# A change to a kernel

A Trainium2 kernel in raw Bass. Each change is traced through the code before it is run; then its result is given, and at the end why.

## The inputs

From the reference program:

~~~python
D_MODEL = 1024
BATCH = 1
SEQ = 512
DEPTH = 1
HEAD_DIM = 64
ROPE_THETA = 10000.0
Q_BLOCK = 128
A_HEADS = 8
A_WIDTH = A_HEADS * HEAD_DIM
A_KV_RANK = 128
A_IDX_HEADS = 4
A_IDX_DIM = 64
A_TOPK_MAX = 256
B_HEADS = 8
B_GROUPS = 2
B_REP = B_HEADS // B_GROUPS
B_WIDTH = B_HEADS * HEAD_DIM
B_KV_WIDTH = B_GROUPS * HEAD_DIM
B_CMP_STRIDE = 16
B_CMP_LEN = 2 * B_CMP_STRIDE
B_CMP_HIDDEN = 256
B_SLC_LEN = 64
B_SLC_TOP = 16
B_WINDOW = 512
D_FF = 2816
MIX_IN_WIDTH = (A_WIDTH + A_KV_RANK + A_IDX_HEADS * A_IDX_DIM + A_IDX_DIM + A_IDX_HEADS
                + B_WIDTH + 6 * B_KV_WIDTH + 3 * B_HEADS + 2 * D_MODEL)
N_MOD = 9
ALPHA = (2.0 * DEPTH) ** 0.25
BETA = (8.0 * DEPTH) ** -0.25
LN_EPS = 1e-5
NEG = -1e30
FORCE_BONUS = 1e4
kernel_name = "hybrid_dsa_nsa_macaron_deepnorm_adaln"
_drawn_inputs = setup_inputs
def setup_inputs(seed: int = 0) -> dict:
    key = jax.random.key(seed)
    ks = jax.random.split(key, 32)
    L = DEPTH
    def w(k, shape, fan_in, scale=1.0):
        return jax.random.normal(k, (L,) + shape, jnp.float32) * (scale * fan_in ** -0.5)
    def gain(k, n):
        return 1.0 + 0.02 * jax.random.normal(k, (L, n), jnp.float32)
    def bias(k, shape):
        return 0.02 * jax.random.normal(k, (L,) + shape, jnp.float32)
    D = D_MODEL
    return {
        "x": jax.random.normal(ks[0], (BATCH, SEQ, D), jnp.float32),
        "c": jax.random.normal(ks[1], (BATCH, D), jnp.float32),
        "w_ada": w(ks[2], (D, N_MOD * D), D),
        "b_ada": bias(ks[3], (N_MOD * D,)),
        "ffn1_w_in": w(ks[4], (D, 2 * D_FF), D),
        "ffn1_w_out": w(ks[5], (D_FF, D), D_FF, BETA),
        "ln1_g": gain(ks[6], D),
        "ln1_b": bias(ks[7], (D,)),
        "w_mix_in": w(ks[8], (D, MIX_IN_WIDTH), D),
        "kv_norm_g": gain(ks[9], A_KV_RANK),
        "w_kv_up": w(ks[10], (A_KV_RANK, 2 * HEAD_DIM), A_KV_RANK),
        "cmp_pe_k": 0.1 * jax.random.normal(ks[11], (L, B_CMP_LEN, HEAD_DIM), jnp.float32),
        "cmp_w1_k": w(ks[12], (B_CMP_LEN * HEAD_DIM, B_CMP_HIDDEN), B_CMP_LEN * HEAD_DIM),
        "cmp_w2_k": w(ks[13], (B_CMP_HIDDEN, HEAD_DIM), B_CMP_HIDDEN),
        "cmp_pe_v": 0.1 * jax.random.normal(ks[14], (L, B_CMP_LEN, HEAD_DIM), jnp.float32),
        "cmp_w1_v": w(ks[15], (B_CMP_LEN * HEAD_DIM, B_CMP_HIDDEN), B_CMP_LEN * HEAD_DIM),
        "cmp_w2_v": w(ks[16], (B_CMP_HIDDEN, HEAD_DIM), B_CMP_HIDDEN),
        "w_br_a": w(ks[17], (A_WIDTH, D), A_WIDTH),
        "w_br_b": w(ks[18], (B_WIDTH, D), B_WIDTH),
        "w_mix_out": w(ks[19], (D, D), D, BETA),
        "ln2_g": gain(ks[20], D),
        "ln2_b": bias(ks[21], (D,)),
        "ffn2_w_in": w(ks[22], (D, 2 * D_FF), D),
        "ffn2_w_out": w(ks[23], (D_FF, D), D_FF, BETA),
        "ln3_g": gain(ks[24], D),
        "ln3_b": bias(ks[25], (D,)),
    }
def setup_inputs(seed=0):
    import zlib
    import numpy as np
    out = dict(_drawn_inputs(seed))
    spreads = {}
    factors = {'b_ada': 4.503,
     'ln1_g': 2.684,
     'ln1_b': 2.769,
     'kv_norm_g': 8.0,
     'cmp_pe_k': 8.0,
     'cmp_w1_k': 3.404,
     'cmp_w2_k': 3.312,
     'cmp_pe_v': 8.0,
     'ln2_g': 7.89,
     'ln2_b': 7.405,
     'ln3_g': 8.082,
     'ln3_b': 8.003}
    for name, (base, spread) in spreads.items():
        noise = np.random.default_rng([zlib.crc32(name.encode()), seed]).standard_normal(out[name].shape)
        drawn = base * np.exp(spread * noise) if base else spread * noise
        out[name] = __import__('jax').numpy.asarray(drawn.astype(out[name].dtype))
    for name, factor in factors.items():
        out[name] = (out[name] * factor).astype(out[name].dtype)
    return out
~~~

## The kernel

This version passes the check below. Parts that the changes do not touch are left out, as marked.

~~~python
from contextlib import ExitStack
import concourse.bass as bass
from concourse import mybir
F32 = mybir.dt.float32
F32R = mybir.dt.float32r
BF16 = mybir.dt.bfloat16
ACT = mybir.ActivationFunctionType
ALU = mybir.AluOpType
AX = mybir.AxisListType.X
P = 128
S = 512
D = 1024
DC = D // P
FF = 2816
FC = FF // P
HD = 64
QB = S // P
NH = 8
HC = NH * HD // P
NI = 4
TOPK = S // 4
ALPHA = 2.0 ** 0.25
EPS = 1e-5
NEG = -1e30
TAKEN = -3e38
NMOD = 9
NADA = NMOD * DC
NC = 31
CW = 32
CL2 = 16
UW = DC * P
OUT_UNITS = 3
FFN_UNITS = 2 * FC + OUT_UNITS * DC
MIX0 = FFN_UNITS
N_ROPE = 12
N_MIX = 18
N_GATE = 2 * DC
G0 = MIX0 + N_MIX
BR0 = G0 + N_GATE
MO0 = BR0 + DC
FFN2 = MO0 + DC
UNITS = FFN2 + FFN_UNITS
RAW = 4
SPLIT = 2
CREDIT = 2
ADA_FIRST = 2 * DC
ADA_LATE = ADA_FIRST + 2 * FC
ADA_RING = 2
TURN_LAG, VALUE_LAG, SUM_LAG, CUT_LAG = 4, 6, 7, 8
ADA_WITH = [[ADA_LATE + 2 * c, ADA_LATE + 2 * c + 1] if c < 4 else [ADA_LATE + 4 + c] for c in range(DC)]
V_BADA, V_LN, V_KVG = 0, NADA, NADA + 6 * DC
V_N = V_KVG + 1
C_ID, C_CAUSAL, C_CMP, C_VALID = 0, P, 2 * P, 2 * P + QB * CW
C_N = C_VALID + QB
M_W2K, M_W2V, M_WK, M_WV, M_PEK, M_PEV = 0, 256, 384, 512, 576, 608
M_N = 640
def batch(q):
    return max(1, S // (P * (q + 1)))
def schedule():
    items = []
    for q in range(QB):
        items += [("a", q, h) for h in range(0, NH, batch(q))]
        items.append(("c", q, 0))
        for g in range(2):
            items += [(kind, q, h) for kind in "sw" for h in range(4 * g, 4 * g + 4, batch(q))]
    return items
def decoder_layer(nc, x_t, c_row, w_ada_t, vecs, consts, rope_tab, small_w, cmp_w1, stream, out):
# ... lines 68 to 70 left out
    for i, (kind, q, h) in enumerate(items):
# ... lines 72 to 83 left out
    with ctx:
        def sb(name, shape, dt=F32, stack=ctx):
            return stack.enter_context(nc.sbuf_tensor(name, shape, dt))
        def sem(name):
            return ctx.enter_context(nc.semaphore(name))
# ... lines 89 to 92 left out
        tmp = [sb(f"tmp{i}", [P, S]) for i in range(8)]
        vec = sb("vec", [P, V_N])
        con = sb("con", [P, C_N])
        smw = sb("smw", [P, M_N])
        mod = sb("mod", [P, NADA])
        aff = sb("aff", [P, 12, DC])
        ones_d = sb("ones_d", [P, P])
        ones_r = sb("ones_r", [P, P])
        eps = sb("eps", [P, 1])
        warm = sb("warm", [P, 1])
        ident_b = sb("ident_b", [P, P], BF16)
        causal_b = sb("causal_b", [P, P], BF16)
        wi = sb("wi", [P, QB, NI])
        gb = sb("gb", [P, QB, 3 * NH])
        kcmp = sb("kcmp", [P, 2, CW])
        vbd = sb("vbd", [P, 2, 4 * HD])
        sums = sb("sums", [P, QB, 4, NH])
        fac = sb("fac", [P, 4, NH])
        nmax = sb("nmax", [P, 4, 4])
        nmax_c = sb("nmax_c", [P, NH])
        ub = [tmp[0], tmp[1], tmp[6], tmp[7]]
        pause = sb("pause", [P, 1])
        max8 = sb("max8", [P, 3, 8])
        with ExitStack() as use_u:
            u_hi = sb("u_hi", [P, DC, S], F32R, use_u)
            u_lo = sb("u_lo", [P, DC, S], F32R, use_u)
        y_hi = [sb(f"y_hi{m}", [P, HC, S], F32R) for m in range(2)]
        y_lo = [sb(f"y_lo{m}", [P, HC, S], F32R) for m in range(2)]
        k_a = tmp[4]
        probs = [tmp[i] for i in (0, 1, 2, 5, 7)]
        y_part, y_sum = tmp[3], tmp[4]
        probs_t_hi, probs_t_lo = w_hi, w_lo
        cmp_s = tmp[6][:, :NH * CW].rearrange("p (h c) -> p h c", h=NH)
        cmp_t = tmp[6][:, NH * CW:]
        with ExitStack() as use_start:
            ada_first = sb("ada_first", [P, ADA_FIRST, D], F32, use_start)
        with ExitStack() as use_ffn:
            h_hi = sb("h_hi", [P, FC, S], F32R, use_ffn)
            h_lo = sb("h_lo", [P, FC, S], F32R, use_ffn)
            ada = [sb(f"ada{i}", [P, D], F32, use_ffn) for i in range(ADA_RING)]
            c_act = sb("c_act", [P, D], F32, use_ffn)
        with ExitStack() as mixers:
            with ExitStack() as use_rope:
                roped = sb("roped", [P, N_ROPE, S], F32, use_rope)
            v_s = sb("v_s", [P, QB * 2, 2, HD], F32R, mixers)
# ... lines 138 to 146 left out
        with ExitStack() as early:
            ki2 = sb("ki2", [P, S], F32, early)
            small = sb("small", [P, S], F32, early)
            kvl = sb("kvl", [P, S], F32, early)
            kvsq = sb("kvsq", [P, S], F32, early)
            kc = sb("kc", [P, S], F32, early)
            vc = sb("vc", [P, S], F32, early)
            vs_t = sb("vs_t", [P, S], F32, early)
            vw_t = sb("vw_t", [P, S], F32, early)
            cmp_in = [sb(f"cmp_in{t}", [P, CL2, 2, NC], F32, early) for t in range(2)]
            hid_k = sb("hid_k", [P, 2, 2, CW], F32, early)
            hid_v = sb("hid_v", [P, 2, 2, 4, CW], F32, early)
            cs_tab = sb("cs_tab", [P, 2, S], F32, early)
            acc = [sb(f"acc{q}", [P, P * (q + 1)], F32, early) for q in range(1, QB)]
        k_hi = sb("k_hi", [P, 5, S], F32R)
        k_lo = sb("k_lo", [P, 5, S], F32R)
        q_cut = [sb(f"q_cut{m}", [P, NH, P], F32R) for m in range(2)]
        bank = [ctx.enter_context(nc.psum_tensor(f"bank{i}", [P, S], F32)) for i in range(8)]
        ident = con[:, C_ID:C_ID + P]
        causal = con[:, C_CAUSAL:C_CAUSAL + P]
        cmp_mask = con[:, C_CMP:C_VALID].rearrange("p (q c) -> p q c", q=QB)
        cos, sin = cs_tab[:, 0, :], cs_tab[:, 1, :]
        w2k = smw[:, M_W2K:M_W2V].rearrange("p (a b) -> p a b", a=2)
        w2v = smw[:, M_W2V:M_WK].rearrange("p (a b) -> p a b", a=2)
        pe_tab = [smw[:, o:o + 32].rearrange("p (a l) -> p a l", a=2) for o in (M_PEK, M_PEV)]
        c_loaded, vec_loaded, con_loaded = sem("c_loaded"), sem("vec_loaded"), sem("con_loaded")
        rope_loaded, w1_loaded = sem("rope_loaded"), sem("w1_loaded")
        raw_loaded = [sem(f"raw_loaded{i}") for i in range(RAW)]
        chunk_loaded = [sem(f"chunk_loaded{k}") for k in range(DC)]
        ada_loaded = [sem(f"ada_loaded{i}") for i in range(ADA_RING)]
        hi_ready, lo_ready = sem("hi_ready"), sem("lo_ready")
        units_done = sem("units_done")
        consts_ready = sem("consts_ready")
# ... lines 180 to 196 left out
        s_done, max_done, exp_done = sem("s_done"), sem("max_done"), sem("exp_done")
        fac_ready, scaled = sem("fac_ready"), sem("scaled")
        t_done, t_hi_done, t_read, pv_done = sem("t_done"), sem("t_hi_done"), sem("t_read"), sem("pv_done")
# ... lines 200 to 202 left out
        v_cut, q_hi_done, q_ready = sem("v_cut"), sem("q_hi_done"), sem("q_ready")
# ... lines 204 to 212 left out
        def query_pieces(m, q):
            pieces = []
            for r in range(2):
                rows = slice(r * HD, (r + 1) * HD)
                src = roped[rows, (2, 8)[m]:(2, 8)[m] + 4, q * P:(q + 1) * P]
                heads = slice(r, NH, 2) if m == 0 else slice(r * 4, r * 4 + 4)
                other = slice((1 - r) * HD, (2 - r) * HD)
                pieces.append((src, q_cut[m][rows, heads, :], q_cut[m][other, heads, :]))
            return pieces
        def pair_heads(tile, q, t):
            heads = max(2, batch(q))
            apart = S if batch(q) == 1 else P * (q + 1)
            return tile[:, :heads * apart].rearrange("p (h k) -> p h k", h=heads)[:, :, t * P:(t + 1) * P]
        def branch_gate(kind, q, h, heads):
            at = NH * "csw".index(kind) + h
            return gb[:, q, at:at + heads]
        def y_cut(tile, r):
            q, x = r // 4, r % 2
            return tile[r % 4 // 2][:, 2 * x:2 * x + 2, q * P:(q + 1) * P]
# ... lines 232 to 234 left out
            def load_unit(slot, u):
                src = stream[bass.ts(u, 1), :, :].rearrange("a p n -> (a p) n")
                sp.dma_start(raw[slot][:, :], src).then_inc(raw_loaded[slot], 16)
            def load_ada(slot, b):
                src = w_ada_t[bass.ts(b, 1), :, :].rearrange("a p n -> (a p) n")
                sp.dma_start(ada[slot][:, :], src).then_inc(ada_loaded[slot], 16)
            def units(first, count, with_ada=False):
                with sp.Fori(0, count // RAW) as it:
                    for k in range(RAW):
                        sp.wait_ge(lo_ready, it * RAW + (first + k - RAW + 1))
                        load_unit((first + k) % RAW, it * RAW + (first + k))
                        if with_ada:
                            sp.wait_ge(ada_done, it * RAW + (ADA_FIRST + k - ADA_RING + 1))
                            load_ada(k % ADA_RING, it * RAW + (ADA_FIRST + k))
# ... lines 249 to 287 left out
        def _(pool):
            nc.gpsimd.memset(ones_d[:, :], 1.0 / D).then_inc(consts_ready, 1)
            nc.gpsimd.memset(ones_r[:, :], 1.0 / P).then_inc(consts_ready, 1)
            nc.gpsimd.memset(warm[:, :], 1.0).then_inc(consts_ready, 1)
            nc.gpsimd.memset(eps[:, :], EPS).then_inc(consts_ready, 1)
            nc.gpsimd.memset(vbd[:, :, :], 0.0).then_inc(consts_ready, 1)
            nc.gpsimd.memset(kcmp[:, :, :], 0.0).then_inc(consts_ready, 1)
            pool.wait_ge(con_loaded, 32)
            nc.gpsimd.tensor_copy(ident_b[:, :], ident).then_inc(consts_ready, 1)
            nc.gpsimd.tensor_copy(causal_b[:, :], causal).then_inc(consts_ready, 1)
            def centre(p):
                pool.wait_ge(mean_ready, p + 1)
                for k in range(DC):
                    nc.gpsimd.tensor_tensor(xa[:, k, :], xa[:, k, :], tmp[2][:, :], ALU.subtract).then_inc(centred, 1)
            centre(0)
            pool.wait_ge(units_done, MIX0 + CREDIT)
            nc.gpsimd.memset(hid_k[:, :, :, :], 0.0).then_inc(consts_ready, 1)
            nc.gpsimd.memset(hid_v[:, :, :, :, :], 0.0).then_inc(consts_ready, 1)
            pool.wait_ge(rope_done, N_ROPE + 2)
            for first in (2, 8):
                q = roped[:, first:first + 4, :]
                nc.gpsimd.tensor_scalar(q, q, HD ** -0.5, 0.0, ALU.mult, ALU.add).then_inc(q_scaled, 1)
            def queries_lo(m, q):
                for r, (src, hi, lo) in enumerate(query_pieces(m, q)):
                    pool.wait_ge(q_hi_done, 4 * q + 2 * m + r + 1)
                    nc.gpsimd.tensor_tensor(lo, src, hi.bitcast(F32), ALU.subtract).then_inc(q_ready, 1)
                    pool.wait_ge(q_ready, 4 * q + 2 * m + r + 1)
            pool.wait_ge(q_scaled, 2)
            for m in range(2):
                queries_lo(m, 0)
            for n, (j, src, rows, to) in enumerate(key_pieces):
                pool.wait_ge(k_hi_done, len(key_pieces))
                nc.gpsimd.tensor_tensor(k_lo[to, j, :], src, k_hi[rows, j, :].bitcast(F32), ALU.subtract)\
                    .then_inc(k_ready, 1)
                pool.wait_ge(k_ready, n + 1)
            for i, (kind, q, h) in enumerate(items):
                heads = NH if kind == "c" else batch(q)
                width = CW if kind == "c" else P * (q + 1)
                p = probs[i % 5][:, :heads * width].rearrange("p (h k) -> p h k", h=heads)
                pool.wait_ge(fac_ready, i + 1)
                if heads == 1 and kind != "a":
                    nc.gpsimd.tensor_scalar(p, p, fac[:, i % 4, :1], branch_gate(kind, q, h, 1), ALU.mult, ALU.mult)\
                        .then_inc(scaled, 1)
                else:
                    nc.gpsimd.tensor_tensor(p, p, fac[:, i % 4, :heads].unsqueeze(2).to_broadcast([P, heads, width]),
                                            ALU.mult).then_inc(scaled, 1)
                if q + 1 < QB and i in (last_a[q], last_b[q]):
                    pool.wait_ge(scaled, i + 1)
                    queries_lo(int(i == last_b[q]), q + 1)
            centre(1)
            centre(2)
        @block.tensor
        def _(pe):
            def unit(u, slot, groups):
                pe.wait_ge(lo_ready, u + 1)
                at = 0
                for psum, x_hi, x_lo, chunks, first, last in groups:
                    for n, k in enumerate(chunks):
                        w = slice(at * P, (at + 1) * P)
                        one, end = first and n == 0, last and n == len(chunks) - 1
                        nc.tensor.matmul(psum, w_hi[slot][:, w], x_hi[:, k, :], start=one, stop=False)
                        nc.tensor.matmul(psum, w_hi[slot][:, w], x_lo[:, k, :], start=False, stop=False)
                        mm = nc.tensor.matmul(psum, w_lo[slot][:, w], x_hi[:, k, :], start=False, stop=end)
                        at += 1
                mm.then_inc(units_done, 1)
            def first_pair(u, psums, ready, count, x_hi=u_hi, x_lo=u_lo):
                pe.wait_ge(lo_ready, u + 2)
                for k in range(DC):
                    pe.wait_ge(ready, count + k + 1)
                    w = slice(k * P, (k + 1) * P)
                    for i, psum in enumerate(psums):
                        slot = (u + i) % SPLIT
                        nc.tensor.matmul(psum, w_hi[slot][:, w], x_hi[:, k, :], start=k == 0, stop=False)
                        nc.tensor.matmul(psum, w_hi[slot][:, w], x_lo[:, k, :], start=False, stop=False)
                        mm = nc.tensor.matmul(psum, w_lo[slot][:, w], x_hi[:, k, :], start=False, stop=k == DC - 1)
                        if k == DC - 1:
                            mm.then_inc(units_done, 1)
            def ffn(f, u0, phase):
                def hidden(j, u, jj):
                    pe.wait_ge(silu_done, j + 1)
                    unit(u, 0, [(bank[2 * jj][:, :], u_hi, u_lo, range(DC), True, True)])
                    pe.wait_ge(hmul_done, j + 1)
                    unit(u + 1, 1, [(bank[2 * jj + 1][:, :], u_hi, u_lo, range(DC), True, True)])
# ... lines 371 to 374 left out
                with pe.Fori(0, FC // 2 - 1) as it:
                    for jj in range(2):
                        hidden(it * 2 + (FC * f + 2 + jj), it * 4 + (u0 + 4 + 2 * jj), jj)
                def output(it, cc, last=False):
                    pe.wait_ge(z_done, it * 2 + (2 * DC * f + cc + 1))
                    for n in range(OUT_UNITS):
                        ks = range(8 * n, min(8 * n + 8, FC))
                        u = it * (2 * OUT_UNITS) + (u0 + 2 * FC + cc * OUT_UNITS + n)
                        pe.wait_ge(h_ready, FC * f + ks[-1] + 1)
                        if last and n == OUT_UNITS - 1:
                            stats(phase, "sums")
                        unit(u, (cc * OUT_UNITS + n) % SPLIT,
                             [(bank[4 + cc][:, :], h_hi, h_lo, ks, n == 0, n == OUT_UNITS - 1)])
# ... lines 388 to 416 left out
            pe.wait_ge(mix_evac, CREDIT + 2)
            nc.tensor.matmul(bank[2][:, :], ones_r[:, :], kvsq[:, :], start=True, stop=True).then_inc(ms_done, 1)
            for q in range(QB):
                tr = nc.tensor.transpose(bank[3][:, q * P:(q + 1) * P], small[:, q * P:(q + 1) * P], ident)
            tr.then_inc(small_turned, 1)
            def gate_chunk(b, c):
                u = G0 + b
                if c == 0:
                    pe.wait_ge(gate_done, b + 1)
                    pe.wait_ge(lo_ready, u + 1)
                slot, w = u % SPLIT, slice(c * P, (c + 1) * P)
                nc.tensor.matmul(bank[6 + b % 2][:, :], w_hi[slot][:, w], u_hi[:, c, :], start=c == 0, stop=False)
                nc.tensor.matmul(bank[6 + b % 2][:, :], w_hi[slot][:, w], u_lo[:, c, :], start=False, stop=False)
                mm = nc.tensor.matmul(bank[6 + b % 2][:, :], w_lo[slot][:, w], u_hi[:, c, :], start=False, stop=c == DC - 1)
                if c == DC - 1:
                    mm.then_inc(units_done, 1)
            def hidden_layer(t, chunk):
                pe.wait_ge(cmp_in_ready, 4 * (t + 1))
                for hc in range(2):
                    for l in range(CL2):
                        mm = nc.tensor.matmul(bank[t][:, hc * 64:hc * 64 + 2 * NC], w1[:, t, l, hc * P:(hc + 1) * P],
                                              cmp_in[t][:, l, :, :].rearrange("p g i -> p (g i)"),
                                              start=l == 0, stop=l == CL2 - 1)
                        if l % 4 == 3:
                            gate_chunk(chunk // DC, chunk % DC)
                            chunk += 1
                mm.then_inc(hid_done, 1)
# ... lines 444 to 459 left out
            pe.wait_ge(hid_ready, 2 + 16)
            nc.tensor.matmul(bank[0][:, :], smw[:, M_WK:M_WV], kvl[:, :], start=True, stop=True).then_inc(kv_done, 1)
            for t in range(QB):
                mm = nc.tensor.matmul(bank[1][:, t * HD:(t + 1) * HD], kvl[:, t * P:(t + 1) * P],
# ... lines 464 to 467 left out
            for n, src in enumerate((vs_t, vw_t)):
                for t in range(QB):
                    tr = nc.tensor.transpose(bank[2 + n][:, t * P:(t + 1) * P], src[:, t * P:(t + 1) * P], ident)
                tr.then_inc(v_turned, 1)
            pe.wait_ge(relu_done, (QB - 1) * NI)
            for hc in range(2):
# ... lines 474 to 486 left out
            def scores(i):
                kind, q, h = items[i]
                keys = P * (q + 1)
                if i >= 3:
                    pe.wait_ge(exp_done, i - 2)
                ps = bank[i % 3]
                if kind == "c":
                    heads = ps[:, :NH * CW].rearrange("p (g c i) -> p c g i", g=2, c=NH // 2)
                    for c in range(NH // 2):
                        mm = nc.tensor.matmul(heads[:, c, :, :], roped[:, 8 + c, q * P:(q + 1) * P],
                                              kcmp[:, :, :].rearrange("p g i -> p (g i)"), start=True, stop=True)
                    mm.then_inc(s_done, 1)
# ... lines 499 to 501 left out
                for hh in range(h, h + batch(q)):
                    to = ps[:, (hh - h) * keys:(hh - h + 1) * keys]
                    j = 0 if kind == "a" else (1 if kind == "s" else 3) + hh // 4
                    query = q_cut[int(kind != "a")][:, hh, :]
                    nc.tensor.matmul(to, query, k_hi[:, j, :keys], start=True, stop=False)
                    nc.tensor.matmul(to, query, k_lo[:, j, :keys], start=False, stop=False)
                    if kind == "a" and q:
                        pe.wait_ge(mask_ready, q)
                        mm = nc.tensor.matmul(to, ident_b[:, :], mask_a[q - 1][:, :], start=False, stop=True)
                    else:
                        mm = nc.tensor.matmul(to[:, keys - P:], ident_b[:, :], causal_b[:, :], start=False, stop=True)
                mm.then_inc(s_done, 1)
            def turns(i):
                kind, q, h = items[i]
                if i >= 2:
                    pe.wait_ge(t_read, i - 1)
                pe.wait_ge(scaled, i + 1)
                for t in range(2 if kind == "c" else batch(q) * (q + 1)):
                    tr = nc.tensor.transpose(bank[3 + i % 2][:, t * P:(t + 1) * P], probs[i % 5][:, t * P:(t + 1) * P], ident)
                tr.then_inc(t_done, 1)
            def values(u):
                r, its = pairs[u]
                kind, q, h = items[its[0]]
                pe.wait_ge(t_read, its[-1] + 1)
                first, last = u == 0 or pairs[u - 1][0] != r, its[-1] == result_end[r]
                if first and r >= 3:
                    pe.wait_ge(y_summed, r - 2)
                ps = bank[5 + r % 3]
                heads = max(2, batch(q))
                to = ps[:, h % 4 * P:(h % 4 + heads) * P].rearrange("p (h k) -> p h k", h=heads)
                if kind == "w" and last:
                    for x in range(4):
                        nc.tensor.matmul(ps[:HD, x * P:(x + 1) * P], vbd[:, h // 4, x * HD:(x + 1) * HD],
                                         cmp_t[:, h // 4 * P:(h // 4 + 1) * P], start=False, stop=False)
                for t in range(q + 1):
                    v = v_a[:, t, :, :] if kind == "a" else (v_s if kind == "s" else v_w)[:, 2 * t + h // 4, :, :]
                    v = v.rearrange("p a d -> p (a d)")
                    for n, part in enumerate((probs_t_hi, probs_t_lo)):
                        mm = nc.tensor.matmul(to, v, pair_heads(part[u % 2], q, t), start=first and t == 0 and n == 0,
                                              stop=last and t == q and n == 1)
                mm.then_inc(pv_done, 1)
            pe.wait_ge(k_ready, len(key_pieces))
# ... lines 544 to 576 left out
        def _(act):
            def copy(to, of, scale=1.0):
                return nc.scalar.activation(to, of, ACT.Copy, scale=scale)
            def hi_at(base, it, per, n):
                u = base + n
                act.wait_ge(raw_loaded[u % RAW], it * (16 * per // RAW) + 16 * (u // RAW + 1))
                act.wait_ge(units_done, it * per + (u + 1))
                copy(w_hi[u % SPLIT][:, :], raw[u % RAW][:, :]).then_inc(hi_ready, 1)
            def unit_hi(u):
                if u < UNITS:
                    act.wait_ge(raw_loaded[u % RAW], 16 * (u // RAW + 1))
                    act.wait_ge(units_done, u + 1)
                    copy(w_hi[u % SPLIT][:, :], raw[u % RAW][:, :]).then_inc(hi_ready, 1)
            def inputs(p, ready):
                def hi(k):
                    act.wait_ge(ub_ready, p * DC + k + 1)
                    copy(u_hi[:, k, :], ub[k % 4][:, :]).then_inc(uh_ready, 1)
# ... lines 594 to 605 left out
            def squares(z0, u0, per, residual):
                for c in range(DC):
                    late = per - 1 if c == DC - 1 else per
                    scale, shift = residual(c)
                    nc.scalar.activation(xa[:, c, :], xa[:, c, :], ACT.Identity, scale=scale, bias=shift)\
                        .then_inc(xa_ready, 1)
                    for n in range(late):
                        unit_hi(u0 + c * per + n + 2)
                    act.wait_ge(z_done, CREDIT + z0 + c + 1)
                    if c >= 2:
                        act.wait_ge(added_done, z0 // DC * (DC - 1) + c - 1)
                    nc.scalar.activation(tmp[6 + c % 2][:, :], xa[:, c, :], ACT.Square).then_inc(sq_done, 1)
            def norm(p, next_unit):
                unit_hi(next_unit)
                act.wait_ge(stats_done, 2 * p + 1)
                copy(tmp[2][:, :], bank[6][:, :]).then_inc(mean_ready, 1)
                nc.scalar.activation(tmp[3][:, :], bank[6][:, :], ACT.Square).then_inc(mean2_ready, 1)
                nc.scalar.activation(warm[:, :], warm[:, :], ACT.Sqrt)
                act.wait_ge(var_ready, p + 1)
                nc.scalar.activation(tmp[3][:, :], tmp[3][:, :], ACT.Sqrt).then_inc(std_ready, 1)
            def ffn(f, u0, residual):
                with act.Fori(0, FC // 2) as it:
                    for jj in range(2):
                        j = it * 2 + (FC * f + jj)
                        hi_at(u0, it, 4, 2 * jj + 2)
                        act.wait_ge(units_done, it * 4 + (u0 + 2 * jj + 1 + CREDIT))
                        nc.scalar.activation(tmp[jj][:, :], bank[2 * jj][:, :], ACT.Silu).then_inc(silu_done, 1)
                        hi_at(u0, it, 4, 2 * jj + 3)
                        act.wait_ge(hmul_done, j + (CREDIT + 1))
                        act.wait_ge(consts_ready, 1)
                        copy(h_hi[:, bass.ts(it * 2 + jj, 1), :], tmp[2 + jj][:, :].unsqueeze(1)).then_inc(hh_done, 1)
                squares(2 * DC * f, u0 + 2 * FC, OUT_UNITS, residual)
            act.sem_inc(silu_done, CREDIT)
# ... lines 639 to 647 left out
            def swap(to, of, rows):
                for r in range(0, rows, 64):
                    copy(to[r:r + 32, :], of[r + 32:r + 64, :])
                    last = copy(to[r + 32:r + 64, :], of[r:r + 32, :])
                return last
# ... lines 653 to 683 left out
            copy(wi[:, :, :], turned[:, :, HD:HD + NI], scale=NI ** -0.5).then_inc(small_read, 1)
            nc.scalar.activation(gb[:, :, :], turned[:, :, HD + NI:HD + NI + 3 * NH], ACT.Sigmoid).then_inc(small_read, 1)
            def gate(b):
                act.wait_ge(units_done, G0 + b + 1 + CREDIT)
                nc.scalar.activation(gates[:, b, :], bank[6 + b % 2][:, :], ACT.Sigmoid).then_inc(gate_done, 1)
            act.wait_ge(consts_ready, 10)
            def hidden(t):
                act.wait_ge(hid_done, t + 1)
                for hc in range(2):
                    hid = bank[t][:, hc * 64:hc * 64 + 2 * NC].rearrange("p (g i) -> p g i", g=2)
                    if t == 0:
                        nc.scalar.activation(hid_k[:, hc, :, 0:NC], hid, ACT.Silu).then_inc(hid_ready, 1)
                    else:
                        for g in range(2):
                            for r in range(4):
                                nc.scalar.activation(hid_v[:, hc, g, r, 0:NC], hid[:, g, :], ACT.Silu)\
                                    .then_inc(hid_ready, 1)
# ... lines 701 to 728 left out
            for g in range(2):
                rows = slice(g * HD, (g + 1) * HD)
                copy(kcmp[rows, g, :], bank[4][rows, g * CW:(g + 1) * CW]).then_inc(cmp_read, 1)
            act.wait_ge(cmp_done, 2)
            for g in range(2):
                for r in range(4):
                    copy(vbd[r * CW:(r + 1) * CW, g, r * HD:(r + 1) * HD],
                         bank[5][r * CW:(r + 1) * CW, g * HD:(g + 1) * HD]).then_inc(cmp_read, 1)
            def queries_hi(m, q):
                for src, hi, _ in query_pieces(m, q):
                    copy(hi, src).then_inc(q_hi_done, 1)
            def keys_hi(pieces):
                for j, src, rows, to in pieces:
                    copy(k_hi[to, j, :], src).then_inc(k_hi_done, 1)
            beside = [lambda: keys_hi(key_pieces[1:5]), lambda: keys_hi(key_pieces[5:]),
                      lambda: queries_hi(0, 0), lambda: queries_hi(1, 0)]
            for b in range(4):
                unit_hi(G0 + b + 6)
                gate(b + 4)
                if b == 2:
                    act.wait_ge(q_scaled, 2)
                if b == 3:
                    act.wait_ge(rope_done, N_ROPE + 4)
                    keys_hi(key_pieces[:1])
                beside[b]()
            for b in range(8, N_GATE - 2):
                unit_hi(G0 + b + 2)
                gate(b)
            def exps(i):
                kind, q, h = items[i]
                act.wait_ge(max_done, i + 1)
                if i >= 5:
                    act.wait_ge(t_done, i - 4)
                if kind == "c":
                    nc.scalar.activation(probs[i % 5][:, :NH * CW], tmp[6][:, :NH * CW], ACT.Exp).then_inc(exp_done, 1)
                else:
                    keys = P * (q + 1)
                    for b in range(batch(q)):
                        col = slice(b * keys, (b + 1) * keys)
                        last = nc.scalar.activation(probs[i % 5][:, col], bank[i % 3][:, col], ACT.Exp,
                                                    bias=nmax[:, i % 4, b:b + 1],
                                                    accum_out=sums[:, q, "aswc".index(kind), h + b:h + b + 1])
                    last.then_inc(exp_done, 1)
                if q + 1 < QB and i in (last_a[q], last_b[q]):
                    queries_hi(int(i == last_b[q]), q + 1)
            def turned_hi(i):
                if items[i][0] == "c":
                    return
                u, part = pair_of[i]
                q = items[i][1]
                act.wait_ge(t_done, i + 1)
                if u >= 2:
                    act.wait_ge(pv_done, u - 1)
                width = batch(q) * (q + 1) * P
                copy(probs_t_hi[u % 2][:, part * S:part * S + width], bank[3 + i % 2][:, :width]).then_inc(t_hi_done, 1)
            results = {i: r for r, i in result_end.items()}
            for i in range(3):
# ... lines 786 to 821 left out
        def _(dve):
            count, turn = [0], [None]
            def mark(instruction):
                instruction.then_inc(dve_step, 1)
                count[0] += 1
            def hold():
                dve.wait_ge(dve_step, count[0] if turn[0] is None else turn[0][0] * turn[0][1] + count[0])
            def step(instruction):
                mark(instruction)
                hold()
            tt = nc.vector.tensor_tensor
            def lo_at(u0, it, per, n):
                u = u0 + n
                dve.wait_ge(hi_ready, u + 1 if it is None else it * per + (u + 1))
                tt(w_lo[u % SPLIT][:, :], raw[u % RAW][:, :], w_hi[u % SPLIT][:, :].bitcast(F32), ALU.subtract)\
                    .then_inc(lo_ready, 1)
            def unit_lo(u):
                if u < UNITS:
                    lo_at(u, None, 0, 0)
            def ada_block(slot, turn, b):
                dve.wait_ge(ada_loaded[slot], turn)
                ada_product(ada[slot][:, :], b)
            def ada_product(w, b):
                nc.vector.scalar_tensor_tensor(out=w, in0=w, scalar=1.0, in1=c_act[:, :],
                                               op0=ALU.mult, op1=ALU.mult, accum_out=mod[:, bass.ts(b, 1)])\
                    .then_inc(ada_done, 1)
            def add_bias(b0, b1):
                dve.wait_ge(ada_done, b1)
                step(tt(mod[:, b0:b1], mod[:, b0:b1], vec[:, V_BADA + b0:V_BADA + b1], ALU.add))
            def group(m):
                return mod[:, m * DC:(m + 1) * DC]
            def ln(n):
                return vec[:, V_LN + n * DC:V_LN + (n + 1) * DC]
            def prepare(at, g, b, shift, scale):
                step(nc.vector.tensor_scalar(aff[:, at + 1, :], group(scale), 1.0, None, ALU.add))
                step(tt(aff[:, at, :], aff[:, at + 1, :], ln(g), ALU.mult))
                step(tt(aff[:, at + 1, :], aff[:, at + 1, :], ln(b), ALU.mult))
                step(tt(aff[:, at + 1, :], aff[:, at + 1, :], group(shift), ALU.add))
                step(nc.vector.tensor_scalar(aff[:, at + 2, :], ln(g), ALPHA, None, ALU.mult))
                step(nc.vector.tensor_scalar(aff[:, at + 3, :], ln(b), ALPHA, None, ALU.mult))
            def input_lo(p, k):
                dve.wait_ge(uh_ready, p * DC + k + 1)
                tt(u_lo[:, k, :], ub[k % 4][:, :], u_hi[:, k, :].bitcast(F32), ALU.subtract).then_inc(u_ready, 1)
            def inputs(p):
                for k in range(DC):
                    dve.wait_ge(centred, (p - 1) * DC + k + 1)
                    tt(xa[:, k, :], xa[:, k, :], tmp[3][:, :], ALU.mult).then_inc(t_ready, 1)
                    if k >= 2:
                        input_lo(p, k - 2)
                for k in range(DC - 2, DC):
                    input_lo(p, k)
            def outputs(z0, u0, per, gate, sublayer):
                step(nc.vector.memset(tmp[4][:, :], 0.0))
                step(nc.vector.memset(tmp[5][:, :], 0.0))
                for c in range(DC):
# ... lines 877 to 884 left out
                    nc.vector.scalar_tensor_tensor(out=xa[:, c, :], in0=bank[4 + c % 2][:, :], scalar=gate(c),
                                                   in1=xa[:, c, :], op0=ALU.mult, op1=ALU.add).then_inc(z_done, 1)
                    if c == DC - 1:
                        break
# ... lines 889 to 897 left out
            def norm(p, next_unit):
                unit_lo(next_unit)
                dve.wait_ge(mean2_ready, p + 1)
                dve.wait_ge(stats_done, 2 * p + 2)
                step(tt(tmp[3][:, :], bank[7][:, :], tmp[3][:, :], ALU.subtract))
                nc.vector.tensor_scalar(tmp[3][:, :], tmp[3][:, :], 0.0, EPS, ALU.max, ALU.add).then_inc(var_ready, 1)
                dve.wait_ge(std_ready, p + 1)
                step(nc.vector.reciprocal(tmp[3][:, :], tmp[3][:, :]))
            def ffn(f, u0, sublayer):
                with dve.Fori(0, FC // 2) as it:
                    for jj in range(2):
# ... lines 909 to 916 left out
                        dve.wait_ge(silu_done, j + (CREDIT + 1))
                        tt(tmp[2 + jj][:, :], bank[2 * jj + 1][:, :], tmp[jj][:, :], ALU.mult).then_inc(hmul_done, 1)
                        dve.wait_ge(hh_done, j + 1)
                        tt(h_lo[:, bass.ts(it * 2 + jj, 1), :], tmp[2 + jj][:, :].unsqueeze(1),
# ... lines 921 to 950 left out
            def rotate(to, x, turned, rows, count, part):
                tt(part[:rows, :], x[:rows, :], cos[:rows, :], ALU.mult)
                step(tt(turned[:rows, :], turned[:rows, :], sin[:rows, :], ALU.mult))
                tt(to, part[:rows, :] if count is None else part[:rows, :].unsqueeze(1),
                   turned[:rows, :] if count is None else turned[:rows, :].unsqueeze(1), ALU.add).then_inc(rope_done, 1)
            dve.wait_ge(rope_loaded, 16)
            unit_lo(MIX0 + 2)
# ... lines 958 to 992 left out
            nc.vector.scalar_tensor_tensor(out=kvl[:, :], in0=kvl[:, :], scalar=vec[:, V_KVG:V_KVG + 1], in1=kvsq[:, :],
                                           op0=ALU.mult, op1=ALU.mult).then_inc(kvn_ready, 1)
            unit_lo(G0 + 2)
            dve.wait_ge(small_read, 1)
            for n in range((QB - 1) * NI):
# ... lines 998 to 1002 left out
                if h == 0:
                    nc.vector.tensor_scalar(a, r, wi[:, q, h:h + 1], None, ALU.mult).then_inc(acc_done, 1)
                else:
                    dve.wait_ge(acc_done, n)
                    nc.vector.scalar_tensor_tensor(out=a, in0=r, scalar=wi[:, q, h:h + 1], in1=a,
                                                   op0=ALU.mult, op1=ALU.add).then_inc(acc_done, 1)
            dve.wait_ge(acc_done, (QB - 1) * NI)
            for q in range(1, QB):
# ... lines 1011 to 1013 left out
                def beside(x):
                    hold()
                    if x is None:
                        return nc.vector.memset(pause[:, :], 0.0)
                    u = u0 + x // 2
                    cols = slice(x % 2 * UW // 2, (x % 2 + 1) * UW // 2)
                    if x % 2 == 0:
                        dve.wait_ge(hi_ready, u + 1 if it is None else it * 4 + (u + 1))
                    part = tt(w_lo[u % SPLIT][:, cols], raw[u % RAW][:, cols], w_hi[u % SPLIT][:, cols].bitcast(F32),
                              ALU.subtract)
                    if x % 2:
                        part.then_inc(lo_ready, 1)
# ... lines 1026 to 1051 left out
            for q in range(3):
                nc.vector.tensor_scalar(mask_a[q][:, :], acc[q][:, :], TAKEN / 2, NEG, ALU.is_gt, ALU.mult)\
                    .then_inc(mask_ready, 1)
            def maxima(i):
# ... lines 1056 to 1058 left out
                if kind != "c":
                    if i >= 4:
                        dve.wait_ge(exp_done, i - 3)
                    heads = ps[:, :batch(q) * P * (q + 1)].rearrange("p (b k) -> p b k", b=batch(q))
                    nc.vector.tensor_reduce(nmax[:, i % 4, :batch(q)], heads, AX, ALU.max, negate=True)\
                        .then_inc(max_done, 1)
                    return
                mask = cmp_mask[:, q, :].unsqueeze(1).to_broadcast([P, NH, CW])
                step(tt(cmp_s[:, :, :], ps[:, :NH * CW].rearrange("p (h c) -> p h c", h=NH), mask, ALU.add))
                step(nc.vector.tensor_reduce(nmax_c[:, :], cmp_s[:, :, :], AX, ALU.max, negate=True))
                tt(cmp_s[:, :, :], cmp_s[:, :, :], nmax_c[:, :].unsqueeze(2).to_broadcast([P, NH, CW]), ALU.add)\
                    .then_inc(max_done, 1)
            def factors(i):
                kind, q, h = items[i]
                heads = NH if kind == "c" else batch(q)
                total = sums[:, q, "aswc".index(kind), h:h + heads]
                f = fac[:, i % 4, :heads]
                dve.wait_ge(exp_done, i + 1)
                if i >= 4:
                    dve.wait_ge(scaled, i - 3)
                if kind == "c":
                    p = probs[i % 5][:, :NH * CW].rearrange("p (h c) -> p h c", h=NH)
                    step(nc.vector.tensor_reduce(total, p, AX, ALU.add))
                if kind == "a" or heads == 1:
                    nc.vector.reciprocal(f, total).then_inc(fac_ready, 1)
                    return
                step(nc.vector.reciprocal(f, total))
                gate = tt(f, f, branch_gate(kind, q, h, heads), ALU.mult)
                if kind == "c":
                    step(gate)
                    gate = nc.vector.tensor_scalar(f, f, con[:, C_VALID + q:C_VALID + q + 1], None, ALU.mult)
                gate.then_inc(fac_ready, 1)
            def turned_lo(i):
                kind, q, h = items[i]
                ps = bank[3 + i % 2]
                if kind == "c":
                    dve.wait_ge(t_done, i + 1)
                    nc.vector.tensor_copy(cmp_t, ps[:, :2 * P]).then_inc(t_read, 1)
                    return
                u, part = pair_of[i]
                col = slice(part * S, part * S + batch(q) * (q + 1) * P)
                dve.wait_ge(t_hi_done, cut_no[i] + 1)
                tt(probs_t_lo[u % 2][:, col], ps[:, :col.stop - col.start], probs_t_hi[u % 2][:, col].bitcast(F32),
                   ALU.subtract).then_inc(t_read, 1)
            def sum_up(r):
                dve.wait_ge(y_part_ready, r + 1)
                if r:
                    dve.wait_ge(y_ready, r)
                for odd in range(2):
                    rows = slice(odd * HD, (odd + 1) * HD)
                    a, b = [x[:HD, :].rearrange("p (c o k) -> p c o k", c=2, o=2)[:, :, odd, :]
                            for x in (bank[5 + r % 3], y_part)]
                    add = tt(y_sum[rows, :2 * P].rearrange("p (c k) -> p c k", c=2), a, b, ALU.add)
                add.then_inc(y_summed, 1)
            def cut(r):
                dve.wait_ge(y_hi_done, r + 1)
                tt(y_cut(y_lo, r), y_sum[:, :2 * P].rearrange("p (c k) -> p c k", c=2), y_cut(y_hi, r).bitcast(F32),
                   ALU.subtract).then_inc(y_ready, 1)
# ... lines 1117 to 1131 left out
            for c in range(DC):
# ... lines 1133 to 1135 left out
                tt(tmp[b][:, :], bank[2 * b][:, :], gates[:, c, :], ALU.mult)
                tt(tmp[2 + b][:, :], bank[2 * b + 1][:, :], gates[:, DC + c, :], ALU.mult).then_inc(merge_done, 1)
                dve.wait_ge(merge_done, CREDIT + c + 1)
                tt(tmp[b][:, :], tmp[b][:, :], tmp[2 + b][:, :], ALU.add).then_inc(mf_ready, 1)
# ... lines 1140 to 1149 left out
            for k in range(DC):
                dve.wait_ge(centred, 2 * DC + k + 1)
                tt(xa[:, k, :], xa[:, k, :], tmp[3][:, :], ALU.mult).then_inc(t_ready, 1)
def _layout(inputs, np):
    f = {k: np.asarray(v) for k, v in inputs.items()}
    def unit_blocks(w):
        k, n = w.shape
        return w.reshape(k // P, P, n // P, P).transpose(2, 1, 0, 3).reshape(n // P, P, k)
    def ffn(w_in, w_out):
        a, b = unit_blocks(w_in[:, :FF]), unit_blocks(w_in[:, FF:])
        first = np.stack([a, b], 1).reshape(2 * FC, P, UW)
        o = unit_blocks(w_out)
        o = np.concatenate([o, np.zeros((DC, P, OUT_UNITS * UW - FF), o.dtype)], 2)
        return [first, o.reshape(DC, P, OUT_UNITS, UW).transpose(0, 2, 1, 3).reshape(OUT_UNITS * DC, P, UW)]
# ... lines 1164 to 1172 left out
    stream = np.concatenate(
        ffn(f["ffn1_w_in"][0], f["ffn1_w_out"][0]) + [mix, br, unit_blocks(f["w_mix_out"][0])]
        + ffn(f["ffn2_w_in"][0], f["ffn2_w_out"][0]), 0)
    def col(v):
        return v.reshape(-1, P).T
    vecs = np.concatenate([col(f[k][0]) for k in ("b_ada", "ln1_g", "ln1_b", "ln2_g", "ln2_b", "ln3_g", "ln3_b", "kv_norm_g")], 1)
# ... lines 1179 to 1181 left out
    def pe(v):
        v = v.reshape(CL2, 2, HD).transpose(2, 1, 0).reshape(HD, 2 * CL2)
        return np.concatenate([v, v], 0)
# ... lines 1185 to 1214 left out
def kernel(**inputs):
    import numpy as np
    import concourse.bacc as bacc
    from concourse.bass_utils import run_bass_kernel_spmd
    arrays = _layout(inputs, np)
    nc = bacc.Bacc("TRN2", target_bir_lowering=False, num_devices=1)
    args = [nc.dram_tensor(k, a.shape, mybir.dt.from_np(a.dtype), kind="ExternalInput").ap()
            for k, a in arrays.items()]
    out = nc.dram_tensor("out", (P, DC, S), F32, kind="ExternalOutput").ap()
    decoder_layer(nc, *args, out)
    got = run_bass_kernel_spmd(nc, [arrays], core_ids=[0]).results[0]["out"]
    return np.ascontiguousarray(got.transpose(1, 0, 2).reshape(D, S).T).reshape(1, S, D)
~~~

## The check

Each version is built for the chip and then run in the instruction-level simulator with its race detector on. The run must end, and the outputs must be finite and agree with the reference within bounds. A version can fail by a data race, a semaphore race, a deadlock, NaN or inf, wrong values, a read of memory that it has not written, or a refusal by the build. The simulator fills memory that was never written with NaN and refuses most reads of bytes that still belong to an earlier tile.

## Change 1, to the kernel above

~~~diff
--- before.py
+++ after.py
@@ -47,6 +47,7 @@
 ADA_LATE = ADA_FIRST + 2 * FC
 ADA_RING = 2
 TURN_LAG, VALUE_LAG, SUM_LAG, CUT_LAG = 4, 6, 7, 8
+PROBS, FACTORS = 8, 8
 ADA_WITH = [[ADA_LATE + 2 * c, ADA_LATE + 2 * c + 1] if c < 4 else [ADA_LATE + 4 + c] for c in range(DC)]
 V_BADA, V_LN, V_KVG = 0, NADA, NADA + 6 * DC
 V_N = V_KVG + 1
@@ -107,7 +108,7 @@
         kcmp = sb("kcmp", [P, 2, CW])
         vbd = sb("vbd", [P, 2, 4 * HD])
         sums = sb("sums", [P, QB, 4, NH])
-        fac = sb("fac", [P, 4, NH])
+        fac = sb("fac", [P, FACTORS, NH])
         nmax = sb("nmax", [P, 4, 4])
         nmax_c = sb("nmax_c", [P, NH])
         ub = [tmp[0], tmp[1], tmp[6], tmp[7]]
@@ -119,7 +120,6 @@
         y_hi = [sb(f"y_hi{m}", [P, HC, S], F32R) for m in range(2)]
         y_lo = [sb(f"y_lo{m}", [P, HC, S], F32R) for m in range(2)]
         k_a = tmp[4]
-        probs = [tmp[i] for i in (0, 1, 2, 5, 7)]
         y_part, y_sum = tmp[3], tmp[4]
         probs_t_hi, probs_t_lo = w_hi, w_lo
         cmp_s = tmp[6][:, :NH * CW].rearrange("p (h c) -> p h c", h=NH)
@@ -161,6 +161,7 @@
         k_hi = sb("k_hi", [P, 5, S], F32R)
         k_lo = sb("k_lo", [P, 5, S], F32R)
         q_cut = [sb(f"q_cut{m}", [P, NH, P], F32R) for m in range(2)]
+        probs = [tmp[i] for i in (0, 1, 2, 5, 7)] + [sb(f"probs{i}", [P, S]) for i in range(PROBS - 5)]
         bank = [ctx.enter_context(nc.psum_tensor(f"bank{i}", [P, S], F32)) for i in range(8)]
         ident = con[:, C_ID:C_ID + P]
         causal = con[:, C_CAUSAL:C_CAUSAL + P]
@@ -323,13 +324,13 @@
             for i, (kind, q, h) in enumerate(items):
                 heads = NH if kind == "c" else batch(q)
                 width = CW if kind == "c" else P * (q + 1)
-                p = probs[i % 5][:, :heads * width].rearrange("p (h k) -> p h k", h=heads)
+                p = probs[i % PROBS][:, :heads * width].rearrange("p (h k) -> p h k", h=heads)
                 pool.wait_ge(fac_ready, i + 1)
                 if heads == 1 and kind != "a":
-                    nc.gpsimd.tensor_scalar(p, p, fac[:, i % 4, :1], branch_gate(kind, q, h, 1), ALU.mult, ALU.mult)\
+                    nc.gpsimd.tensor_scalar(p, p, fac[:, i % FACTORS, :1], branch_gate(kind, q, h, 1), ALU.mult, ALU.mult)\
                         .then_inc(scaled, 1)
                 else:
-                    nc.gpsimd.tensor_tensor(p, p, fac[:, i % 4, :heads].unsqueeze(2).to_broadcast([P, heads, width]),
+                    nc.gpsimd.tensor_tensor(p, p, fac[:, i % FACTORS, :heads].unsqueeze(2).to_broadcast([P, heads, width]),
                                             ALU.mult).then_inc(scaled, 1)
                 if q + 1 < QB and i in (last_a[q], last_b[q]):
                     pool.wait_ge(scaled, i + 1)
@@ -517,7 +518,7 @@
                     pe.wait_ge(t_read, i - 1)
                 pe.wait_ge(scaled, i + 1)
                 for t in range(2 if kind == "c" else batch(q) * (q + 1)):
-                    tr = nc.tensor.transpose(bank[3 + i % 2][:, t * P:(t + 1) * P], probs[i % 5][:, t * P:(t + 1) * P], ident)
+                    tr = nc.tensor.transpose(bank[3 + i % 2][:, t * P:(t + 1) * P], probs[i % PROBS][:, t * P:(t + 1) * P], ident)
                 tr.then_inc(t_done, 1)
             def values(u):
                 r, its = pairs[u]
@@ -757,15 +758,15 @@
             def exps(i):
                 kind, q, h = items[i]
                 act.wait_ge(max_done, i + 1)
-                if i >= 5:
-                    act.wait_ge(t_done, i - 4)
+                if i >= PROBS:
+                    act.wait_ge(t_done, i - PROBS + 1)
                 if kind == "c":
-                    nc.scalar.activation(probs[i % 5][:, :NH * CW], tmp[6][:, :NH * CW], ACT.Exp).then_inc(exp_done, 1)
+                    nc.scalar.activation(probs[i % PROBS][:, :NH * CW], tmp[6][:, :NH * CW], ACT.Exp).then_inc(exp_done, 1)
                 else:
                     keys = P * (q + 1)
                     for b in range(batch(q)):
                         col = slice(b * keys, (b + 1) * keys)
-                        last = nc.scalar.activation(probs[i % 5][:, col], bank[i % 3][:, col], ACT.Exp,
+                        last = nc.scalar.activation(probs[i % PROBS][:, col], bank[i % 3][:, col], ACT.Exp,
                                                     bias=nmax[:, i % 4, b:b + 1],
                                                     accum_out=sums[:, q, "aswc".index(kind), h + b:h + b + 1])
                     last.then_inc(exp_done, 1)
@@ -1072,12 +1073,12 @@
                 kind, q, h = items[i]
                 heads = NH if kind == "c" else batch(q)
                 total = sums[:, q, "aswc".index(kind), h:h + heads]
-                f = fac[:, i % 4, :heads]
+                f = fac[:, i % FACTORS, :heads]
                 dve.wait_ge(exp_done, i + 1)
-                if i >= 4:
-                    dve.wait_ge(scaled, i - 3)
+                if i >= FACTORS:
+                    dve.wait_ge(scaled, i - FACTORS + 1)
                 if kind == "c":
-                    p = probs[i % 5][:, :NH * CW].rearrange("p (h c) -> p h c", h=NH)
+                    p = probs[i % PROBS][:, :NH * CW].rearrange("p (h c) -> p h c", h=NH)
                     step(nc.vector.tensor_reduce(total, p, AX, ALU.add))
                 if kind == "a" or heads == 1:
                     nc.vector.reciprocal(f, total).then_inc(fac_ready, 1)
~~~

### Trace

1. The hunks in order.
- Constants: adds `PROBS, FACTORS = 8, 8`.
- `fac` grows from `[P, 4, NH]` to `[P, 8, NH]`.
- `probs` over `tmp` 0, 1, 2, 5, 7 is removed from its early place.
- `probs` is made again after `q_cut`, with three new `[P, S]` fp32 tensors.
- GpSimd: `p` and `fac` use `i % 8`.
- TensorE `turns`: reads `probs[i % 8]`.
- ScalarE `exps`: writes `probs[i % 8]`, and the guard becomes `t_done >= i - 7` for i >= 8.
- VectorE `factors`: `fac[:, i % 8]`, guard `scaled >= i - 7` for i >= 8, and the `c` reduction reads `probs[i % 8]`.

2. Items. `batch` gives 4, 2, 1, 1 for q = 0..3. For q = 0: item 0 is a/h0, 1 is a/h4, 2 is c, 3 is s/h0, 4 is w/h0, 5 is s/h4, 6 is w/h4. For q = 1: items 7 to 10 are a, and 11 is c. Items 0..4 use the same `tmp` buffers as before. Item 5 first writes `probs0`, item 6 `probs1`, item 7 `probs2`, and item 8 returns to `tmp[0]`.

3. Probs ring. Does item 8 overwrite item 0 too early? `act.wait_ge(t_done, i - PROBS + 1)` is `t_done >= 1`, so item 0's transposes have finished. Middle trip i = 20: slot 4, last held by item 12, wait 13, which covers items 0..12. The last item follows the same arithmetic. Between the exp and the transpose, GpSimd scales in place: `turns` waits `scaled >= i + 1` and then increments `t_done`. The exp's wait therefore covers the GpSimd access too. The count is exact.

4. Factor ring. `factors(8)` writes slot 0 after `scaled >= 1`, so GpSimd has finished with item 0's factor. `factors(20)` writes slot 4 after `scaled >= 13`, and the previous user is item 12. VectorE and GpSimd index with the same `FACTORS`. GpSimd waits `fac_ready >= i + 1` before reading.

5. Where do the new tensors lie? The `early` stack has closed when `k_hi` is allocated, so `k_hi` starts at `early`'s base (offset 0 here). `k_hi` takes 5 * 512 * 4 = 10240 bytes, `k_lo` brings it to 20480, and the two `q_cut` of 4096 each bring it to 28672. So `probs0` is 28672..30720, `probs1` 30720..32768 and `probs2` 32768..34816.

6. What did `early` keep there? Eight `[P, S]` tensors end at 16384. Two `cmp_in` of 3968 end at 24320, `hid_k` at 24832, `hid_v` at 26880, `cs_tab` at 30976. `acc` for q = 1, 2, 3 is 1024, 1536 and 2048 bytes, ending at 32000, 33536 and 35584. So `probs0` covers part of `cs_tab`. `probs1` covers its tail, all of `acc[0]` and half of `acc[1]`. `probs2` covers the rest of `acc[1]` and most of `acc[2]`. This is a real new overlay: before the change nothing after `early` reached `acc`.

7. Can item 6's exp overwrite an accumulator that the top-k code still needs? Item 6 has q = 0, and its `scores` never wait on `mask_ready` (only `if kind == "a" and q` does). The order must come from elsewhere. `exps(6)` waits `max_done >= 7`, incremented by `maxima(6)` on VectorE. In that engine's program the mask loop `nc.vector.tensor_scalar(mask_a[q][:, :], acc[q][:, :], ...)` for all three q stands before `maxima` is even defined, hence before any call. The Trainium skill's PSUM page calls the VectorE queue strict FIFO.

8. Issue order is not completion order, so is the last read of `acc` finished when `max_done` rises? The skill's VectorE page says that after each operation the next, unless it is one that is not held, waits until the pipe empties. It warns that this does not make a read-after-write on the same engine safe. The hazard here is another: earlier reads against a ScalarE write that happens after a later instruction has completed. Between the masks and `maxima(6)` there is also a semaphore drain: `maxima(2)` runs `step(tt(cmp_s...))`, whose `hold()` waits for completion of an instruction issued after the masks. The printed code uses the same completion property in `rotate`: the unmarked `part` product is followed by a `step`, and the next add reads `part`. With a FIFO datapath the `acc` reads precede `max_done >= 7`. Items 6 and 7 are ordered after them.

9. `cs_tab` under `probs0`. Its readers are the `rotate` calls on VectorE, long before the masks, and VectorE waited `rope_loaded` for the DMA. `exps(5)` after `max_done >= 6` is ordered likewise. `top_rounds` is partly left out, but its VectorE work also stands before the masks in the printed order. A reader on another engine is not visible.

10. Does dropping the closer guards expose something that leaned on them? The old `t_done >= i - 4` held ScalarE near the transposes. Score banks: `scores(i)` waits `exp_done >= i - 2` for `bank[i % 3]`. `nmax` stays at 4 slots, guarded by `exp_done >= i - 3` in `maxima`. `probs_t_hi` has its own `pv_done` wait. Transpose banks have `t_read`. `sums` has separate columns per q, kind and head. Each has its own guard.

11. Compressed buffers. `cmp_s` is rewritten by `maxima(11)`, after item 2's exp. The `factors` calls for early items wait on `exp_done` on the same engine, though their exact lag sits in left-out lines. `cmp_t` is rewritten by `turned_lo(11)` after `turns(11)` on TensorE. By the unchanged `TURN_LAG` 4 and `VALUE_LAG` 6, item 6's values come near iteration 12 and `turns(11)` near 15. The diff changes neither lag.

12. Unwritten reads. Each exp fills exactly `batch * keys` columns, or 256 for `c`. q = 0 writes 512 columns and transposes four 128 blocks; q = 2 writes and transposes 384; `c` writes 256 and transposes two blocks. GpSimd touches the same widths, so stale `acc` bytes are not read.

13. Space. `probs` ends at 34816, below `early`'s 35584, so it raises no peak. `fac` adds 128 bytes everywhere. FFN peak: `tmp` 16384, `xa`, `raw`, `w_hi` and `w_lo` about 49152 (their declarations are left out), the small tensors about 10400, `u_hi`/`u_lo` 32768, and the FFN stack 90112 + 8192 + 4096 = 102400. The sum is 211104, or 211232 with the growth. The usable size is about 208 KiB. Some 1.6 KiB remain before small paddings.

14. Later lives. The FFN buffers may share these addresses, but the second FFN follows the merge, which needs every attention result and thus every transpose of `probs`. The first FFN ended before. New names `probs0..2` meet no printed tensor name. SBUF fp32 operands suit all four engines, and `probs` is used only inside bodies built after its definition.

15. Deadlock. Both changed guards ask for smaller values than before, and nothing new is waited on, so no cycle can be added.

16. Weighing. No fault follows from the printed lines. The riskiest new access is `exps(6)` writing `probs1` over `acc`. It is closed by `act.wait_ge(max_done, i + 1)`, with the mask loop ahead of every `maxima` on VectorE. Remaining doubt lies in left-out allocations and readers, and in how strictly the race detector treats VectorE completion order. The forecast is a pass.

Verdict before the run: it passes the check (chance of passing: 84 in 100).

### Result

The version passed the check.

## Why change 1 passed

A near version failed with a data race:

~~~text
RaceCondition: Single-core race (core 0)
WRITE(q_cut1) without proper synchronization with prior op READ(acc1) which is DVE instruction #421, but this WRITE is only synchronized with DVE instructions through #412.
Prior Instruction I-5585 : DVE Max out=[dt.float32@max8_set:[[24, 128], [1, 8]]] in=[dt.float32@acc1_set:[[256, 128], [1, 256]]] 
Current Instruction I-4019 : ACT Activation out=[dt.float32r@q_cut1_set:[[1024, 64], [1, 512]]] in=[dt.float32@roped_set+4096:[[6144, 64], [512, 4], [1, 128]], 0, 1, 0] func=ActivationFunctionType.Copy  update:S[q_hi_done]++1
~~~

From that version to this one:

~~~diff
--- before.py
+++ after.py
@@ -161,6 +161,6 @@
         k_hi = sb("k_hi", [P, 5, S], F32R)
         k_lo = sb("k_lo", [P, 5, S], F32R)
+        q_cut = [sb(f"q_cut{m}", [P, NH, P], F32R) for m in range(2)]
         probs = [tmp[i] for i in (0, 1, 2, 5, 7)] + [sb(f"probs{i}", [P, S]) for i in range(PROBS - 5)]
-        q_cut = [sb(f"q_cut{m}", [P, NH, P], F32R) for m in range(2)]
         bank = [ctx.enter_context(nc.psum_tensor(f"bank{i}", [P, S], F32)) for i in range(8)]
         ident = con[:, C_ID:C_ID + P]
~~~

The riskiest point is where the three new buffers lie. Counting from the start of `early`, `acc[0]` (named `acc1`) takes bytes 30976 to 32000. With `probs` made after `q_cut`, `q_cut1` is 24576 to 28672 and `probs1` is 30720 to 32768.

So only `probs` reaches the accumulators. Its first write there is item 6's exp, behind `act.wait_ge(max_done, i + 1)`, here 7. VectorE raises that count in `maxima(6)`, which is issued after the top-k work and the `mask_a` loop, the last printed readers of `acc`. Item 7's write to `probs2` waits for 8.

The near version made `probs` first, which moves `q_cut1` to 30720 to 34816. The named write comes from `queries_hi(1, 0)`: its source offset 4096 is 8 * 512, and its 512 elements cover 30720 to 32768, all of `acc1`. By the message, the waits that stand before it, among them those on `q_scaled`, `rope_done` and `units_done`, cover DVE only through #412, while the Max at #421 may still be reading `acc1`.

The rule comes from the code and the message: a reused address whose old readers run on another engine needs a wait that covers them, and the early query cuts have none that covers the last reads of the top-k rounds. The base offset rests partly on left-out allocations; the message agrees with it.

The trace in hindsight. The forecast was right, and step 7 decided it: `exps(6)` waits for `max_done >= 7`, after the mask loop on VectorE. Step 6's overlay holds when recounted, as do steps 3, 4 and 13. 

The trace did not ask what the other order of `q_cut` and `probs` would do, though step 5's offsets give it.

Step 5's base rests partly on allocations left out; the near message fits it. Steps 9 and 11 rest on unseen readers and on lags in a left-out loop, and step 13 on declarations left out. The pass settles the space doubt and, for the simulator's race detector, the ordering doubts in steps 8 and 9. The chip was not run.

To carry over. When buffers are added over a closed allocation stack, compute the new address of every later tensor, and for each one that reaches old data find the first writer's wait that covers the old data's last accesses, reads and writes, on each engine that made them. The order of two allocations can decide this.
